# A change to a kernel

A Trainium2 kernel in Tile. Each change is traced through the code before it is run; then its result is given, and at the end why.

## The inputs

From the reference program:

~~~python
D_MODEL = 1024
BATCH = 1
SEQ = 256
DEPTH = 2
N_MIXERS = 2
N_REC_LAYERS = (DEPTH + 1) // 2
N_ATT_LAYERS = DEPTH // 2
EPS = 1e-6
D_RNN = D_MODEL
RG_BLOCKS = 4
RG_BW = D_RNN // RG_BLOCKS
CONV_W = 4
RG_C = 8.0
H_ATT = 16
D_QK = 64
D_V = 64
D_LAT = 128
H_IDX = 8
D_IDX = 64
TOPK_MAX = 256
Q_BLOCK = 128
ATT_SCALE = D_QK ** -0.5
IDX_W_SCALE = (H_IDX ** -0.5) * (D_IDX ** -0.5)
ATT_IN_SPLITS = [H_ATT * D_QK,
                 H_ATT * D_QK + D_LAT,
                 H_ATT * D_QK + D_LAT + H_IDX * D_IDX,
                 H_ATT * D_QK + D_LAT + H_IDX * D_IDX + D_IDX]
ATT_IN_DIM = ATT_IN_SPLITS[-1] + H_IDX
NUM_BUCKETS = 32
MAX_DISTANCE = 128
MAX_EXACT = NUM_BUCKETS // 2
D_FF = 4 * D_MODEL
DEPTH_2 = 1
GRID_W = 64
CTX_LEN = 256
D_BRANCH = D_MODEL // 2
NA_HEAD_DIM = 64
NA_HEADS = D_BRANCH // NA_HEAD_DIM
WIN_ROWS = 8
WIN_COLS = 16
Q_COLS = 16
BAND_COLS = min(Q_COLS + WIN_COLS, GRID_W)
SHORT_CONV_W = 3
CONF_CONV_W = 31
N_BRANCH = 3
NEG_INF = -1e30
def setup_inputs(seed=0):
    out = dict(first_inputs(seed))
    for name, value in second_inputs(seed + 1).items():
        if name != "x":
            out[name + "_2"] = value
    return out
def setup_inputs(seed=0):
    import zlib
    import numpy as np
    out = dict(_drawn_inputs(seed))
    spreads = {}
    factors = {'rec_b_a': 8.0,
     'rec_b_x': 8.0,
     'att_kv_norm_g': 7.488,
     'ctx_2': 2.742,
     'q_norm_g_2': 8.0,
     'k_norm_g_2': 8.0,
     'rpb_2': 52.912,
     'conv_conf_b_2': 8.0,
     'ln_conf_g_2': 5.851,
     'ln_conf_b_2': 25.811}
    for name, (base, spread) in spreads.items():
        noise = np.random.default_rng([zlib.crc32(name.encode()), seed]).standard_normal(out[name].shape)
        drawn = base * np.exp(spread * noise) if base else spread * noise
        out[name] = __import__('jax').numpy.asarray(drawn.astype(out[name].dtype))
    for name, factor in factors.items():
        out[name] = (out[name] * factor).astype(out[name].dtype)
    return out
~~~

## The kernel

This version passes the check below. Parts that the changes do not touch are left out, as marked.

~~~python
import math
from contextlib import ExitStack
import numpy as np
import concourse.bass as bass
import concourse.tile as tile
from concourse import mybir
from concourse._compat import with_exitstack
F32 = mybir.dt.float32
F32R = mybir.dt.float32r
BF = mybir.dt.bfloat16
AF = mybir.ActivationFunctionType
ALU = mybir.AluOpType
# ... lines 13 to 16 left out
P = 128
S = 256
# ... lines 19 to 30 left out
LOWEST = -3e38
# ... lines 32 to 76 left out
def _layout(i):
    i = {k: np.asarray(v) for k, v in i.items()}
# ... lines 79 to 95 left out
    a["vecs"] = np.concatenate([v[n] for n, _ in VEC_SPEC], axis=1)
# ... lines 97 to 112 left out
    a["w_att_ukv"] = st([i["att_w_uk"][0].transpose(2, 0, 1).reshape(P, D),
# ... lines 114 to 134 left out
    a["rpb"] = rp.reshape(8, 960)[:, ::-1]
    return {k: np.ascontiguousarray(x) for k, x in a.items()}
class _Ctx:
    pass
def _tile_stack(ctx, tc, ins, out):
    nc = tc.nc
    K = _Ctx()
# ... lines 142 to 148 stand in the diff
    act = ctx.enter_context(tc.tile_pool(name="act", bufs=1))
    sm = ctx.enter_context(tc.tile_pool(name="sm", bufs=4))
    psum = ctx.enter_context(tc.tile_pool(name="psum", bufs=4, space=PSUM))
    dram = ctx.enter_context(tc.tile_pool(name="dram", bufs=1, space=DRAM))
    def behind(later, earlier):
        tc.add_manual_dep(later.ins, earlier.ins.name,
                          mybir.DependencyInfo(mybir.DependencyClass.Sync, mybir.DependencyReason.DATA),
                          reason="load order")
    def ps(name, tag="ps"):
        return psum.tile([P, 512], F32, name=name, tag=tag)
# ... lines 159 to 170 left out
    def warm(n):
        for _ in range(n):
# ... lines 173 to 187 left out
    def wt_part(raw, hi, lo, src, sl):
        nc.sync.dma_start(raw[:, sl], src[:, sl])
        a = nc.scalar.activation(hi[:, sl], raw[:, sl], AF.Copy)
        wt.last = (nc.gpsimd if K.pool else nc.vector).tensor_sub(lo[:, sl], raw[:, sl], hi[:, sl].bitcast(F32))
        if K.pin:
            pin(a)
            pin(wt.last)
    def wt(src, k):
        raw, hi, lo = wt_tiles()
        wt_part(raw, hi, lo, src, slice(0, CH))
        return [h.rearrange("p (k c) -> p k c", k=k) for h in (hi, lo)]
    def mm3(o, w, x, first, last):
# ... lines 200 to 202 left out
        nc.tensor.matmul(o, wl, xh, start=False, stop=last)
    def prod_a(o, c, xT, nk=KT, k0=0, col=0):
        for k in range(nk):
            mm3(o, [h[:, k0 + k, col * P:(col + 1) * P] for h in c], xT[k], k == 0, k == nk - 1)
    def pair_a(b, src, j0, xT):
        for j in range(2):
            prod_a(b[:, j * S:(j + 1) * S], wt(src[j0 + j], KT), xT)
    def prod_b(o, c, k, half, xk, t, first, last):
        mm3(o, [h[:, t * P:(t + 1) * P] for h in xk], [h[:, k, half * 512:(half + 1) * 512] for h in c],
            first, last)
    def prod_rows(acc, src, k0, xk, first, last, order, late=False):
        c = [wt(src[k0 + k], 1) for k in range(2)]
        if late:
            for xi in range(2):
                for h, t in order:
                    for k in range(2):
                        for n, w in enumerate(c[k][:2 - xi]):
                            nc.tensor.matmul(acc[t][h], xk[k][xi][:, t * P:(t + 1) * P],
                                             w[:, 0, h * 512:(h + 1) * 512],
                                             start=first and xi + k + n == 0, stop=last and xi == 1 and k == 1)
            return
        for h, t in order:
            for k in range(2):
                prod_b(acc[t][h], c[k], 0, h, xk[k], t, first and k == 0, last and k == 1)
# ... lines 227 to 235 left out
    def tail_rows(acc, src, parts):
        c = [(wt(src[k0 + k], 1), xk[k]) for k0, xk in parts for k in range(2)]
# ... lines 238 to 240 left out
        K.tail = tail_chunks(acc, c, 1)
# ... lines 242 to 244 left out
        K.tail = K.tail[n:] if n else []
# ... lines 246 to 248 left out
    def rms_stat(src, scratch_name, power=neg_half, n=D):
        sq = sm.tile([P, D], F32, name="sq", tag="sq", bufs=1)
        s = sm.tile([P, 1], F32, name="ssq")
        nc.scalar.activation(sq[:, :n], src, AF.Square, accum_out=s)
        m = sm.tile([P, 1], F32, name="ms")
        nc.vector.tensor_scalar(m, s, 1.0 / n, EPS, op0=ALU.mult, op1=ALU.add)
        r = sm.tile([P, 1], F32, name="rstd")
        rms_stat.last = nc.gpsimd.tensor_tensor(r, m, power, op=ALU.pow)
        return r
    def transposed(src, gname, order, w_next, mid, end):
# ... lines 259 to 262 left out
        def turn(t, half):
            b = banks[t, half] = ps("xT_ps")
            for i in range(4):
                k = 4 * half + i
                m = turned(b[:, i * P:(i + 1) * P], src[t][:, k * P:(k + 1) * P])
                if i == 0:
                    pin(m)
# ... lines 270 to 326 left out
        for pr in range(KT // 2):
# ... lines 328 to 334 left out
        for pr, b in enumerate(banks):
# ... lines 336 to 355 left out
    def add_to_x(t, h):
        acc, scale = K.sums
# ... lines 358 to 366 left out
    def rec_layer():
        with tc.tile_pool(name="rec", bufs=2) as rp, tc.tile_pool(name="rec1", bufs=1) as r1:
            xT, first = transposed_first(xt, "mix0", ins["w_rec_in"][0], r1)
            def gate_constants():
# ... lines 371 to 388 left out
                s2 = r1.tile([P, 8], F32, name="sp_s2")
# ... lines 390 to 407 left out
            def phase1(n):
# ... lines 409 to 424 left out
                for j in range(2):
                    ct = 2 * n + j
                    nc.scalar.activation(xc[:, j], xr[:, j], AF.Identity, scale=vec("cw", 24 + ct),
                                         bias=vec("cb", ct))
# ... lines 429 to 443 left out
            def phase2(n):
# ... lines 445 to 457 left out
                for j in range(2):
                    ct = 2 * n + j
                    nc.scalar.activation(thr[:, j], pb[0][:, j * S:(j + 1) * S], AF.Tanh, scale=0.5,
                                         bias=hb[:, ct:ct + 1])
                    nc.scalar.activation(thi[:, j], pb[1][:, j * S:(j + 1) * S], AF.Tanh, scale=0.5,
                                         bias=hb[:, 8 + ct:9 + ct])
                    nc.scalar.activation(a[:, j], thr[:, j], AF.Exp, scale=sp4n[:, ct:ct + 1],
                                         bias=sp4n[:, ct:ct + 1])
                    nc.scalar.activation(tt[:, j], thr[:, j], AF.Tanh, scale=sp4[:, ct:ct + 1],
                                         bias=sp4[:, ct:ct + 1])
# ... lines 468 to 472 left out
                st["last"] = nc.vector.scalar_tensor_tensor(v[:, n], asq, 1.0, tt, op0=ALU.add, op1=ALU.mult)
# ... lines 474 to 516 left out
    def mlp(l, mt, hook):
        order = (1, 0) if l else (0, 1)
        w_up = ins[f"w_up{l}"]
        K.pin = True
        ws = [wt(w_up[0], KT)]
# ... lines 522 to 530 left out
        def up_early(xT):
            first.append(ps("up_ps"))
            up_half(xT, [len(first) - 1], range(4))
        xT = transposed(xt, f"mlp{l}", order, lambda: ws.append(wt(w_up[1], KT)), up_early, up_early)
        up_half(xT, range(2), range(4, KT))
        ws += [wt(w_up[2 + i], KT) for i in range(2)]
        K.pin = False
        sc = []
        for t in range(2):
# ... lines 540 to 542 left out
            sc.append(r2)
        acc = accs()
        def up(g):
# ... lines 546 to 551 left out
            if 0 < g < 15:
                b = ps("up_ps")
                for j in range(2):
                    prod_a(b[:, cols[j]], ws[2 + j] if g == 1 else wt(w_up[2 * g + j], KT), xT)
                K.last = nc.scalar.activation(r, b, AF.Relu)
                square(slice(0, 2 * S))
                return hi, lo
            for j in range(2):
                b = first[j] if g == 0 else ps("up_ps")
                if g:
                    prod_a(b[:, :S], wt(w_up[2 * g + j], KT), xT)
                K.last = nc.scalar.activation(r[:, cols[j]], b[:, :S], AF.Relu)
# ... lines 564 to 571 left out
        prev = None
        for g in range(16):
            cur = up(g)
            hook(g)
            if prev is not None and g < 15:
                down(g - 1, prev)
            if g < 15:
                prev = cur
        tail_rows(acc, ins[f"w_down{l}"], [(2 * g, [[m[:, k * S:(k + 1) * S] for m in hT] for k in range(2)])
                                          for g, hT in ((14, prev), (15, cur))])
        K.sums = acc, sc
    def att_layer():
        with tc.tile_pool(name="att", bufs=1) as a1, tc.tile_pool(name="att2", bufs=2) as a2:
            att_body(a1, a2)
    def att_body(a1, a2):
        K.pin = True
        c = [wt(ins["w_att_in"][0], 4)]
        cki = []
        def cki_rows(xT):
            if not cki:
                cki.append(ps("cki_ps"))
            t = len(cki) - 1
            o = cki[0][:, t * S:(t + 1) * S]
            for i in range(2):
                for k in range(KT):
                    xk = xT[k][i][:, t * P:(t + 1) * P]
                    for n, h in enumerate(c[k // 4][:2 - i]):
                        nc.tensor.matmul(o, xk, h[:, k % 4, :], start=i + k + n == 0, stop=i == 1 and k == KT - 1)
            cki.append(t)
        xT = transposed(xt, "mix1", (0, 1), lambda: c.append(wt(ins["w_att_in"][1], 4)), cki_rows, cki_rows)
        wq = [wt(ins["w_att_in"][2 + i], KT) for i in range(2)]
# ... lines 603 to 614 stand in the diff
        nc.vector.tensor_scalar(low[:, P:], noncausal, LOWEST, None, op0=ALU.mult)
        wis = []
        rB = row_bcast(rs, "rB")
        rB2 = rB[:, None, :].to_broadcast([P, 2, S])
        cks = []
        for t in range(2):
            v = a1.tile([P, 200], F32, name=f"cki{t}")
# ... lines 622 to 627 left out
            wis.append(w)
            cn = a2.tile([P, P], F32, name="cn")
            nc.vector.tensor_scalar(cn, v[:, :P], rc, None, op0=ALU.mult)
            cks.append((kk.rearrange("p a b -> p (a b)"), cn))
        K.pin = True
        wq += [wt(ins["w_att_in"][4 + i], KT) for i in range(2)]
        qiT = []
        def qi_pair(j, between=lambda: None):
            b = ps("qi_ps")
# ... lines 637 to 642 left out
            qiT.extend([q[:, 0], q[:, 1]])
        qi_pair(0)
        cT_ps = ps("cT_ps")
        def turn_c():
            for i in range(2):
                for t in range(2):
                    o = (1 - i) * S + t * P
                    m = turned(cT_ps[:, o:o + P], cks[t][i])
                    if i == 0 and t == 0:
                        tc.keep_in_program_order(m)
        kiT = a1.tile([P, S], F32, name="kiT")
        cTh = a1.tile([P, S], F32R, name="cTh")
# ... lines 655 to 663 stand in the diff
            pin(nc.scalar.activation(cTh, cT_ps[:, :S], AF.Copy, scale=vec("kvg")))
            pin(nc.vector.scalar_tensor_tensor(cTl, cT_ps[:, :S], vec("kvg"), cTh.bitcast(F32),
                                               op0=ALU.mult, op1=ALU.subtract))
            next_q()
        uk = wt(ins["w_att_ukv"][0], 1)
        qi_pair(1, turned_c)
        next_q()
        kT = []
        def k_part(j):
            b = ps("k_ps")
            for i in range(2):
                col = (2 * j + i) * P
                mm3(b[:, i * S:(i + 1) * S], [h[:, 0, col:col + P] for h in uk], (cTh, cTl), True, True)
            k = a1.tile([P, 2, S], F32, name=f"kT{j}")
            nc.scalar.activation(k.rearrange("p a b -> p (a b)"), b, AF.Copy)
            kT.extend([k[:, 0], k[:, 1]])
        vt = [a1.tile([P, D], F32, name=f"v{t}") for t in range(2)]
        def v_part(h):
            for t in range(2):
                b = ps("v_ps")
                mm3(b, [m[:, t * P:(t + 1) * P] for m in (cTh, cTl)],
                    [m[:, 0, h * 512:(h + 1) * 512] for m in uv], True, True)
                nc.scalar.activation(vt[t][:, h * 512:(h + 1) * 512], b, AF.Copy)
        for j in range(2):
            k_part(j)
        msk = []
        def scores(t):
            nk = P * (t + 1)
            sc = [a1.tile([P, nk], F32, name=f"score{t}_{i}") for i in range(2)]
            prev = low[:, S - nk:]
            hb = 512 // nk
            parts = []
            for g in range(8 // hb):
                b = ps("sc_ps")
                par, base = g % 2, (g // 2) * 2 * hb
                hl = [base + par + 2 * j for j in range(hb)]
                o = par * 64
                for j, h in enumerate(hl):
                    nc.tensor.matmul(b[:, j * nk:(j + 1) * nk], qiT[h // 2][o:o + 64, t * P:(t + 1) * P],
# ... lines 703 to 714 stand in the diff
                pin(nc.vector.max(out=mx, in_=sc[rd % 2]))
                pin(nc.vector.match_replace(out=sc[(rd + 1) % 2], in_to_replace=mx, in_values=sc[rd % 2],
                                            imm_value=TAKEN))
                yield
            m = a1.tile([P, nk], F32, name=f"msk{t}")
            if t:
                pin(nc.vector.tensor_scalar(m[:, :P], sc[0][:, :P], TAKEN_CUT, NEG, op0=ALU.is_gt, op1=ALU.mult))
            dg = a2.tile([P, P], F32, name="dg")
            pin(nc.vector.scalar_tensor_tensor(dg, sc[0][:, nk - P:], TAKEN_CUT, noncausal,
                                               op0=ALU.is_gt, op1=ALU.max))
            pin(nc.vector.tensor_scalar(m[:, nk - P:], dg, NEG, None, op0=ALU.mult))
            msk.append(m)
        qT = []
        def q_half(i):
            if i == len(qw):
                next_q()
            if i % 2 == 0:
                q_half.b = ps("q_ps", "acc")
            b = q_half.b
            j = i % 2
            prod_a(b[:, j * S:(j + 1) * S], qw[i], xT)
            if j:
                q = a1.tile([P, 2, S], F32, name=f"qT{i // 2}")
                m = nc.vector.scalar_tensor_tensor(q, b.rearrange("p (j s) -> p j s", j=2), 0.125, rB2,
                                                   op0=ALU.mult, op1=ALU.mult)
                if K.pin:
                    pin(m)
                qT.extend([q[:, 0], q[:, 1]])
        oTh = [a1.tile([P, 4, S], F32R, name=f"oT_hi{hf}") for hf in range(2)]
        oTl = [a1.tile([P, 4, S], F32R, name=f"oT_lo{hf}") for hf in range(2)]
        class Group:
            def __init__(self, hf, t):
                self.hf, self.t, self.o, self.left = hf, t, None, None
                self.den = a2.tile([P, 8], F32, name="den")
        def soft(gr, it0):
            hf, t = gr.hf, gr.t
            nk = P * (t + 1)
            hb = 512 // nk
            base = it0 * hb
            got = []
            for par in range(2):
                mb = a2.tile([P, hb, nk], F32, name="l_mb", tag="l_mb", bufs=4)
                a = tz[:, 8 * hf + base + par, :nk]
                nc.vector.tensor_tensor(mb, bass.AP(tensor=a.tensor, offset=a.offset + nk - 1,
                                                    ap=[a.ap[0], [2 * S, hb], [-1, nk]]),
                                        msk[t][:, None, :].to_broadcast([P, hb, nk]), op=ALU.add)
                got.append((ps("l_ps"), mb, [base + par + 2 * j for j in range(hb)]))
            for j in range(hb):
                for par in range(2):
                    o = 64 * par
                    b, _, hl = got[par]
                    hp = 4 * hf + hl[j] // 2
                    nc.tensor.matmul(b[:, j * nk:(j + 1) * nk], qT[hp][o:o + 64, t * P:(t + 1) * P],
                                     kT[hp][o:o + 64, :nk], start=True, stop=True)
            outs = []
            for b, mb, hl in got:
                mx = a2.tile([P, 4], F32, name="l_mx", bufs=4)
                sl = a2.tile([P, hb, nk], F32, name="l_s", tag="l_s", bufs=4)
                for j, h in enumerate(hl):
                    nc.vector.tensor_tensor_reduce(out=sl[:, j], in0=b[:, j * nk:(j + 1) * nk], in1=mb[:, j],
                                                   op0=ALU.add, op1=ALU.max, scale=1.0, scalar=LOWEST,
                                                   accum_out=mx[:, j:j + 1])
                nm = a2.tile([P, 4], F32, name="l_nm", bufs=4)
                nc.vector.tensor_scalar(nm[:, :hb], mx[:, :hb], -1.0, None, op0=ALU.mult)
                for j, h in enumerate(hl):
                    nc.scalar.activation(sl[:, j], sl[:, j], AF.Exp, bias=nm[:, j:j + 1],
                                         accum_out=gr.den[:, h:h + 1])
                outs.append((sl, hl))
            return outs
        def turn(gr, it, sl, hl):
            t = gr.t
            nk = P * (t + 1)
            pp = ps("pT_ps")
            for j in range(len(hl)):
                for kt in range(t + 1):
                    turned(pp[:, j * nk + kt * P:j * nk + (kt + 1) * P],
                           sl[:, j, kt * P:(kt + 1) * P])
            pT = a2.tile([P, len(hl), nk], F32, name="pT", tag="pT", bufs=3)
            with tc.high_priority(offset=QOFF):
                if it % 2:
                    nc.scalar.activation(pT.rearrange("p a b -> p (a b)"), pp, AF.Copy)
                else:
                    nc.vector.tensor_copy(pT.rearrange("p a b -> p (a b)"), pp)
            return pT
        def weigh(gr, it, sl, hl, pT):
            hf, t = gr.hf, gr.t
            if gr.o is None:
                gr.o = ps("o_ps")
            for j, h in enumerate(hl):
                c = hf * 512 + h * 64
                for kt in range(t + 1):
                    m = nc.tensor.matmul(gr.o[:, h * 64:(h + 1) * 64], pT[:, j, kt * P:(kt + 1) * P],
                                         vt[kt][:, c:c + 64], start=kt == 0, stop=kt == t)
                    if j == 0 and kt == 0:
                        tc.keep_in_program_order(m)
            gr.left -= 1
            if gr.left == 0:
                rd = a2.tile([P, 8], F32, name="rden")
                nc.vector.reciprocal(rd, gr.den)
                ob = a2.tile([P, 8, 64], F32, name="o_sb")
                nc.vector.tensor_mul(ob, gr.o.rearrange("p (h d) -> p h d", h=8),
                                     rd[:, :, None].to_broadcast([P, 8, 64]))
                gr.ob = ob
                done.append(gr)
        done = []
        def finish():
            while done:
                gr = done.pop(0)
                hf, t = gr.hf, gr.t
                oT_ps = ps("oT_ps")
                for j in range(4):
                    m = turned(oT_ps[:, j * P:(j + 1) * P],
                               gr.ob[:, 2 * j:2 * j + 2].rearrange("p h d -> p (h d)"))
# ... lines 828 to 833 left out
        def out_step(g, h, t):
            if not accl:
                accl.append(accs())
            if g not in oc:
                oc[g] = [wt(ins["w_att_o"][2 * g + k], 1) for k in range(2)]
            for k in range(2):
                kk = 2 * (g % 2) + k
                prod_b(accl[0][t][h], oc[g][k], 0, h, [m[g // 2][:, kk] for m in (oTh, oTl)], t,
                       g == 0 and k == 0, g == 3 and k == 1)
        def units(*fs):
            return [lambda f=f, a=a: f(*a) for f, *a in fs]
# ... lines 845 to 900 stand in the diff
        out_step(3, 1, 1)
        K.tail = tail_chunks(accl[0], [(oc[g][k], [m[1][:, 2 * (g % 2) + k] for m in (oTh, oTl)])
                                       for g in (2, 3) for k in range(2)], 0)
        K.sums = accl[0], None
    def t5_bias_rows(const):
        rb = const.tile([NBKT, 16], F32, name="rel_bias")
# ... lines 907 to 909 left out
        b = ps("t5_ps")
# ... lines 911 to 917 left out
    def ada_start():
        cond = vec("cond", 0, 16)
        th = sm.tile([P, 16], F32, name="silu_t", bufs=1)
        behind(nc.scalar.activation(th, cond, AF.Tanh, scale=0.5), wt.last)
        nc.vector.scalar_tensor_tensor(th, th, 1.0, cond, op0=ALU.add, op1=ALU.mult)
        nc.vector.tensor_scalar(th, th, 0.5, None, op0=ALU.mult)
        ada.update(sc=th, ad=const.tile([P, 16, 2], F32, name="ada"))
    def ada_steps(pool):
        rows = []
        yield
        for n in range(2):
            c = pool.tile([P, D], F32, name=f"ada_c{n}", bufs=1)
            behind(nc.gpsimd.dma_start(c, ins["crow"][n].to_broadcast([P, D])), K.last)
            th = pool.tile([P, D], F32, name="ada_t", bufs=1)
            behind(nc.scalar.activation(th, c, AF.Tanh, scale=0.5), K.last)
            nc.vector.scalar_tensor_tensor(c, th, 1.0, c, op0=ALU.add, op1=ALU.mult)
            rows.append(c)
        yield
        dot = pool.tile([P, 16, 2], F32, name="ada_dot", bufs=1)
        for j in range(16):
            raw = raw_tile(ins["w_adaT"][j])
            for n in range(2):
                with tc.high_priority(offset=-DOT):
                    nc.vector.tensor_tensor_reduce(out=th, in0=raw, in1=rows[n], op0=ALU.mult, op1=ALU.add,
                                                   scale=1.0, scalar=0.0, accum_out=dot[:, j, n:n + 1])
            if j < 15:
                yield
        nc.vector.scalar_tensor_tensor(ada["ad"], dot, 0.5, vec("bada", 0, 16)[:, :, None].to_broadcast([P, 16, 2]),
                                       op0=ALU.mult, op1=ALU.add)
        yield
    def gate_steps(b1):
# ... lines 949 to 952 left out
        for k in range(KT):
            yield
            nc.vector.scalar_tensor_tensor(acc, raw_tile(ins["w_adag"][k]), ada["sc"][:, 2 * k:2 * k + 1], acc,
                                           op0=ALU.mult, op1=ALU.add)
    def ada_vectors():
        ad = ada["ad"]
        mod = []
        for n in range(2):
            g = const.tile([P, 8], F32, name=f"mod_g{n}")
            nc.vector.scalar_tensor_tensor(g, ad[:, 8:16, n], 1.0, vec("ng", 0, 8), op0=ALU.add, op1=ALU.mult)
            sh = const.tile([P, 8], F32, name=f"mod_s{n}")
            nc.vector.tensor_copy(sh, ad[:, 0:8, n])
            mod.append((g, sh))
        return mod
    def modulated(src, mod, tiles, scratch):
        out_t = []
        for _ in modulated_steps(src, mod, tiles, scratch, out_t):
            pass
        return out_t
    def modulated_steps(src, mod, tiles, scratch, out_t):
        g, sh = mod
        for pr in range(KT // 2):
            b = ps("mT_ps")
            hi, lo = tiles(pr)
            f = scratch.tile([P, 2, S], F32, name="mod_f", tag="s2", bufs=8)
            for j in range(2):
                k = 2 * pr + j
                for t in range(2):
                    turned(b[:, j * S + t * P:j * S + (t + 1) * P], src[t][:, k * P:(k + 1) * P])
            for j in range(2):
                k = 2 * pr + j
                nc.scalar.activation(f[:, j], b[:, j * S:(j + 1) * S], AF.Identity, scale=g[:, k:k + 1],
                                     bias=sh[:, k:k + 1])
# ... lines 986 to 989 left out
    def block2_early(b1, b2, early):
        mod = ada_vectors()
        fgB = b1.tile([P, D], F32, name="fg_row", tag="yT_hi2")
        behind(nc.sync.dma_start(fgB, ins["fgrow"].to_broadcast([P, D])), K.last)
        win = b1.tile([P, 64], F32, name="win")
        behind(nc.sync.dma_start(win, ins["win"]), K.last)
# ... lines 996 to 998 left out
        for rl in range(2):
            behind(nc.sync.dma_start(nb[rl * 64:(rl + 1) * 64, :8 * NBH],
                                     bass.AP(tensor=rp.tensor, offset=rp.offset + 241 + rl * 64,
                                             ap=[[1, 64], [960, 8], [1, NBH]])), K.last)
        nc.vector.memset(nb[:, 8 * NBH:], 0.0)
        for q in range(4):
            sl = nb[:, q * 768:(q + 1) * 768].rearrange("p (a b) -> p a b", b=64)
            nc.vector.tensor_tensor(sl, sl, win[:, None, :].to_broadcast([P, 12, 64]), op=ALU.add)
        def nb_ap(t, h):
            o = h * NBH + 2 * t * 64
            a = nb[:, o:o + S]
            return bass.AP(tensor=a.tensor, offset=a.offset + S - 1,
                           ap=[a.ap[0], [8 * NBH - o, 2], [-1, S]])
        cx = []
        K.cx = []
# ... lines 1014 to 1026 left out
    def block2(b1, b2, early):
        hcT, nb_ap, win, fgB, shared, mod = early
# ... lines 1029 to 1068 left out
        def turn_mod(t):
            g, sh = mod[0]
            xm = K.cx[t][0]
            for half in range(2):
# ... lines 1073 to 1079 left out
                for i in range(4):
                    k = 4 * half + i
                    pin(nc.scalar.activation(f[:, i], b[:, i * P:(i + 1) * P], AF.Identity, scale=g[:, k:k + 1],
                                             bias=sh[:, k:k + 1]))
# ... lines 1084 to 1090 left out
        K.pin = True
# ... lines 1092 to 1098 left out
        K.pin = False
        for r in range(2):
            ctx_rows(r)()
        K.pin = True
# ... lines 1103 to 1112 left out
        K.pin = False
# ... lines 1114 to 1116 left out
            th = b2.tile(list(src.shape), F32, name=name, tag="s1", bufs=6)
# ... lines 1118 to 1120 left out
        def pair(src, i, ws=None):
            b = ps("z_ps", "acc")
            if ws is None:
# ... lines 1124 to 1142 left out
        def head_stat(b):
            sq = b2.tile([P, 8, 64], F32, name="hn_sq", tag="s2", bufs=8)
            nc.scalar.activation(sq.rearrange("p h d -> p (h d)"), b, AF.Square)
            s = b2.tile([P, 8], F32, name="hn_s")
            nc.vector.reduce_sum(s, sq, axis=AX.X)
            nc.vector.tensor_scalar(s, s, 1.0 / 64, EPS, op0=ALU.mult, op1=ALU.add)
            r = b2.tile([P, 8], F32, name="hn_r")
            nc.gpsimd.tensor_tensor(r, s, neg_half.to_broadcast([P, 8]), op=ALU.pow)
            return b, r
        def head_scale(br, dst, t, gcol):
            b, r = br
            n = b2.tile([P, 8, 64], F32, name="hn_n", tag="s2", bufs=8)
            with tc.issue_after(wt.last.ins):
                nc.vector.tensor_mul(n, b.rearrange("p (h d) -> p h d", h=8), r[:, :, None].to_broadcast([P, 8, 64]))
            return n, dst, t, gcol
        kcT = b1.tile([P, 4, S], F32, name="na_kcT")
        cu = []
        for j in range(4):
# ... lines 1161 to 1164 left out
            th = b2.tile([P, S], F32, name="cc_th", tag="s1", bufs=6)
            nc.scalar.activation(th, b[:, S:], AF.Tanh, scale=0.5)
            nc.vector.scalar_tensor_tensor(u[:, 15:15 + S], th, 1.0, b[:, :S], op0=ALU.add, op1=ALU.mult)
            cu.append(u)
            if j == 1:
                with tc.issue_after(wt.last.ins):
                    stats = [head_stat(kctx[t]) for t in range(2)]
            if j == 2:
                ns = [head_scale(stats[t], kcT, t, vec("kg")) for t in range(2)]
        cc = []
        def conv_steps():
            for j in range(4):
                u = cu[j]
                a = b1.tile([P, S], F32, name=f"cc_a{j}")
                yield nc.vector.tensor_scalar(a, u[:, :S], hw[:, j:j + 1], vec("ccb", j), op0=ALU.mult, op1=ALU.add)
                for k in range(1, 31):
                    t = nc.vector.scalar_tensor_tensor(a, u[:, k:k + S], hw[:, 4 * k + j:4 * k + j + 1], a,
                                                       op0=ALU.mult, op1=ALU.add)
                    if k == 30:
                        cc.append(a)
                    yield t
        conv = conv_steps()
        def taps_on(n, after):
            for i in range(n):
                t = next(conv, None)
                if t is not None:
                    behind(t, after)
        def head_T(n, dst, t, gcol):
            tp = ps("hn_ps")
            for j in range(4):
                turned(tp[:, j * P:(j + 1) * P], n[:, 2 * j:2 * j + 2].rearrange("p h d -> p (h d)"))
            nc.scalar.activation(dst[:, :, t * P:(t + 1) * P], tp.rearrange("p (j s) -> p j s", j=4), AF.Copy,
                                 scale=gcol)
        kT = b1.tile([P, 4, S], F32, name="na_kT")
        qT = b1.tile([P, 4, S], F32, name="na_qT")
# ... lines 1200 to 1203 left out
        ns += [head_scale(stats[t], kT, t, vec("kg")) for t in range(2)]
        bk = [banks("acc"), banks("ps")]
        for r in range(4):
            w = wt(ins["w_qkvz"][4 + r], 2)
            proj_rows(bk[1], w, r, hcT)
            proj_rows(bk[0], w, r, hT)
            taps_on(5, wt.last)
            head_T(*ns[r])
        vv = []
        for s in (0, 1):
            for t in range(2):
                v = b1.tile([P, 512], F32, name=f"na_v{s}{t}")
                nc.scalar.activation(v, bk[s][t], AF.Copy)
                vv.append(v)
        bk = [banks("acc")]
        for r in range(4):
            proj_rows(bk[0], wt(ins["w_qkvz"][8 + r], 2), r, hT)
            taps_on(5, wt.last)
        stats = [head_stat(bk[0][t]) for t in range(2)]
        ns = [head_scale(stats[t], qT, t, qgs) for t in range(2)]
        csz = []
        for i in range(2):
            b = pair(ins["w_cc"], 4 + i)
            th = shared(6 + i, F32, f"cc_z{i}")
            thf = th.rearrange("p a b -> p (a b)")
            nc.scalar.activation(thf, b, AF.Tanh, scale=0.5)
            nc.vector.scalar_tensor_tensor(thf, thf, 1.0, b, op0=ALU.add, op1=ALU.mult)
            csz += [th[:, 0], th[:, 1]]
# ... lines 1232 to 1254 stand in the diff
                turned(pp[:, kt * P:(kt + 1) * P], s[:, kt * P:(kt + 1) * P])
            pT = b2.tile([P, 4, P], F32, name="na_p", tag="s2", bufs=8)
            pf = pT.rearrange("p a b -> p (a b)")
            if h % 2:
                nc.scalar.activation(pf, pp, AF.Copy)
            else:
                nc.vector.tensor_copy(pf, pp)
            return pT
        def na_weigh(t, h, pT):
            if h == 0:
                ops.append(ps("na_o"))
            o_ps = ops[t]
            for kt in range(4):
                m = nc.tensor.matmul(o_ps[:, h * 64:(h + 1) * 64], pT[:, kt], vv[kt][:, h * 64:(h + 1) * 64],
                                     start=kt == 0, stop=kt == 3)
                if kt == 0:
                    tc.keep_in_program_order(m)
            if h == 7:
                rd = b2.tile([P, 8], F32, name="na_rd")
                nc.vector.reciprocal(rd, dens[t])
                ob = b1.tile([P, 8, 64], F32, name=f"na_ob{t}")
                nc.vector.tensor_mul(ob, o_ps.rearrange("p (h d) -> p h d", h=8),
                                     rd[:, :, None].to_broadcast([P, 8, 64]))
                obs.append(ob)
        by = {}
        def bb_first(j):
            b = pair(ins["w_bb"], 2 * j)
            cg = b2.tile([P, S], F32, name="bb_cg", tag="s1", bufs=6)
            nc.scalar.activation(cg, b[:, :S], AF.Copy)
            u = b2.tile([P, S + 2], F32, name="bb_u", tag="s1", bufs=6)
# ... lines 1285 to 1287 left out
            y = b2.tile([P, S], F32, name="bb_y", tag="s1", bufs=6)
            nc.vector.tensor_scalar(y, u[:, :S], vec("csw", j), None, op0=ALU.mult)
            for k in range(1, 3):
                nc.vector.scalar_tensor_tensor(y, u[:, k:k + S], vec("csw", 4 * k + j), y, op0=ALU.mult, op1=ALU.add)
# ... lines 1292 to 1300 left out
        def na_z():
            bk = [banks("acc")]
            for r in range(4):
                proj_rows(bk[0], wt(ins["w_qkvz"][12 + r], 2), r, hT)
            for t in range(2):
                th = b2.tile([P, 512], F32, name="na_z", tag="s2", bufs=8)
                nc.scalar.activation(th, bk[0][t], AF.Tanh, scale=0.5)
                nc.vector.scalar_tensor_tensor(th, th, 1.0, bk[0][t], op0=ALU.add, op1=ALU.mult)
                zz.append(th)
        gts = []
        def gate_pair(i):
            if i == 6:
                gate_pair.late = b1.tile([P, 6, 2, S], F32, name="gates_late", tag="nb")
            b = pair(ins["w_gate"], i)
            th = shared(i, F32, f"gate{i}") if i < 6 else gate_pair.late[:, i - 6]
            nc.scalar.activation(th.rearrange("p a b -> p (a b)"), b, AF.Tanh, scale=0.5)
            gts.append(th)
        fill = []
# ... lines 1319 to 1336 stand in the diff
            pass
        for t in range(2):
            obf = obs[t].rearrange("p h d -> p (h d)")
            nc.vector.scalar_tensor_tensor(obf, obf, 0.5, zz[t], op0=ALU.mult, op1=ALU.mult)
            tp = ps("na_oT")
            for j in range(4):
# ... lines 1343 to 1346 left out
        for h in range(2):
            b = ps("gate_ps")
            nc.tensor.matmul(b, half, ada["gate"][:, h * 512:(h + 1) * 512], start=True, stop=True)
            nc.scalar.activation(gate[:, h * 512:(h + 1) * 512], b, AF.Copy)
        b = ps("mu_ps")
        for j in range(4):
            nc.tensor.matmul(b[:, :S], ones, cc[j], start=j == 0, stop=j == 3)
        bv = ps("var_ps")
        for j in range(4):
            nc.vector.tensor_sub(cc[j], cc[j], b[:, :S])
            sq = b2.tile([P, S], F32, name="cc_sq", tag="s1", bufs=6)
# ... lines 1358 to 1363 left out
        nc.vector.tensor_scalar(va, va, EPS, None, op0=ALU.add)
# ... lines 1365 to 1370 left out
        for j in range(4):
            nc.vector.tensor_mul(cc[j], cc[j], rB)
            th = b2.tile([P, S], F32, name="cc_th", tag="s1", bufs=6)
            nc.scalar.activation(th, cc[j], AF.Tanh, scale=hl[:, j:j + 1], bias=hl[:, 4 + j:5 + j])
            nc.vector.tensor_scalar(cc[j], cc[j], vec("lng", j), vec("lnb", j), op0=ALU.mult, op1=ALU.add)
            nc.vector.scalar_tensor_tensor(th, th, 1.0, cc[j], op0=ALU.add, op1=ALU.mult)
# ... lines 1377 to 1381 left out
        for hf in range(2):
            ms = [b1.tile([P, 2, S], F32, name=f"m{jp}", tag=("na_v10", "na_v11", "na_v00", "na_v01")[2 * hf + jp]) for jp in range(2)]
            for br in range(3):
                for jp in range(2):
                    c = wt(ins["w_bout"][2 * (3 * hf + br) + jp], 4)
                    b = ps("mg_ps")
# ... lines 1388 to 1395 left out
                    nc.vector.scalar_tensor_tensor(dst, g, 1.0, bv, op0=ALU.add, op1=ALU.mult)
# ... lines 1397 to 1403 left out
        for h in range(2):
            for t in range(2):
                sl = slice(h * 512, (h + 1) * 512)
                f = b2.tile([P, 512], F32, name="fin", tag="s2", bufs=8)
# ... lines 1408 to 1411 left out
    with tc.tile_pool(name="mlp0", bufs=2) as mp:
        ada_start()
        def hook0(g):
            if g == 0:
                K.steps = ada_steps(mp)
            if g == 2:
                K.t5_rows = t5_bias_rows(mp)
                K.noncausal = const.tile([P, P], F32, name="noncausal")
                behind(nc.gpsimd.dma_start(K.noncausal, ins["noncausal"]), K.last)
# ... lines 1421 to 1425 left out
    with tc.tile_pool(name="blk", bufs=1) as b1, tc.tile_pool(name="blk2", bufs=2) as b2:
        early = []
        def hook1(g):
            if g == 3:
                K.gen = block2_early(b1, b2, early)
# ... lines 1431 to 1435 left out
        mlp(1, lambda name, dt: b2.tile([P, 2 * S], dt, name=name, tag="s2", bufs=8), hook1)
        block2(b1, b2, early[0])
# ... lines 1438 to 1440 left out
def kernel(**inputs):
# ... lines 1442 to 1444 left out
    arrays, ins = {}, {}
    for name, a in _layout(inputs).items():
        arrays[f"in_{name}_dram"] = a
        ins[name] = nc.dram_tensor(f"in_{name}_dram", a.shape, mybir.dt.from_np(a.dtype),
                                   kind="ExternalInput").ap()
# ... lines 1450 to 1454 left out
~~~

## The check

Each version is built for the chip and then run in the instruction-level simulator with its race detector on. The run must end, and the outputs must be finite and agree with the reference within bounds. A version can fail by a data race, a semaphore race, a deadlock, NaN or inf, wrong values, a read of memory that it has not written, or a refusal by the build. The simulator fills memory that was never written with NaN and refuses most reads of bytes that still belong to an earlier tile. Tile gives a tile its slot at its first write; tiles of one tag take their slots in the order in which the code first writes them, while other ready work may be reordered; a deadlock over slots is found when the kernel is built. The race detector takes semaphore waits and drains, with what follows from them, as order. Queue order serves between TensorE's matmuls and transposes, except in the row-tile case below; on another engine it does not order a compute instruction's write after an earlier compute instruction's read, whatever the distance. It also counts as data races, when nothing orders them, two engines on one PSUM bank and 32-partition quadrant, reads included; two matmuls from different row tiles of one tiling mode into one bank and quadrant; and two Pool instructions in which different Q7 cores both read or both write the same 16 partitions, the cores being counted from each operand's start partition. A wait on an engine's compute instruction covers its earlier compute instructions. Most reads of SBUF or PSUM bytes last written under another tensor's name are refused, padding included.

## Change 1, to the kernel above

~~~diff
--- before.py
+++ after.py
@@ -142,7 +142,6 @@
     K.sums = None
     K.pin = True
     K.pool = False
-    K.raised = 0
     pin = tc.keep_in_program_order
     const = ctx.enter_context(tc.tile_pool(name="const", bufs=1))
     wp = ctx.enter_context(tc.tile_pool(name="wp", bufs=3))
@@ -603,12 +602,14 @@
         K.pin = False
         rs = [rms_stat(xt[t], "r") for t in range(2)]
         b = cki[0]
+        tz_after = wt.last
         tz = a1.tile([P, 16, S], F32, name="tz")
-        def load_tz(qs, after):
-            for q in qs:
-                behind(nc.gpsimd.dma_start(tz[:, 4 * q:4 * q + 4],
+        def load_tz(after):
+            for q in range(4):
+                behind(nc.scalar.dma_start(tz[:, 4 * q:4 * q + 4],
                                            bass.AP(tensor=K.t5_rows.tensor, offset=K.t5_rows.offset + 1 + 4 * q * TZW,
                                                    ap=[[1, P], [TZW, 4], [1, S]])), after)
+        load_tz(tz_after)
         noncausal = K.noncausal
         low = a1.tile([P, S], F32, name="low")
         nc.vector.memset(low[:, :P], 0.0)
@@ -655,9 +656,7 @@
         cTl = a1.tile([P, S], F32R, name="cTl")
         qw = []
         def next_q():
-            K.pool = len(qw) in (2, 3)
             qw.append(wt(ins["w_att_in"][6 + len(qw)], KT))
-            K.pool = False
         def turned_c():
             turn_c()
             pin(nc.scalar.activation(kiT, cT_ps[:, S:], AF.Copy))
@@ -703,12 +702,11 @@
                                      kiT[o:o + 64, :nk], start=True, stop=True)
                 r = a2.tile([P, 512], F32, name="sc_r")
                 rl = nc.scalar.activation(r, b, AF.Relu)
-                if t == 0:
-                    load_tz((2 * g, 2 * g + 1), rl)
                 for j, h in enumerate(hl):
-                    pin(nc.vector.scalar_tensor_tensor(sc[0], r[:, j * nk:(j + 1) * nk], wis[t][:, h:h + 1], prev,
+                    m = pin(nc.vector.scalar_tensor_tensor(sc[0], r[:, j * nk:(j + 1) * nk], wis[t][:, h:h + 1], prev,
                                                        op0=ALU.mult, op1=ALU.add))
                     prev = sc[0]
+                    K.scored = m
                 yield
             for rd in range(8):
                 mx = a2.tile([P, 8], F32, name="top8")
@@ -845,56 +843,55 @@
         def run(steps, n=1):
             for _ in range(n):
                 next(steps, None)
-        s0, s1 = scores(0), scores(1)
-        run(s0, 2)
-        next_q()
-        for _ in range(4):
-            run(s1)
-            run(s0)
-        q_half(0)
-        next_q()
-        run(s0)
-        run(s1)
-        K.pool = True
-        uv = wt(ins["w_att_ukv"][1], 1)
-        K.pool = False
-        run(s0)
-        run(s1)
-        q_half(1)
-        for _ in range(2):
-            run(s0)
-            run(s1)
-        run(s0)
-        q_half(2)
-        q_half(3)
-        v_part(0)
-        next_q()
-        run(s1, 5)
-        K.pin = False
-        plan = {1: units((q_half, 4)), 2: units((k_part, 2), (k_part, 3)), 3: units((q_half, 5)),
-                4: units((v_part, 1)), 6: units((q_half, 6)), 7: units((q_half, 7))}
-        for n in range(4):
-            plan[9 + n] = units(*[(out_step, n // 2, n % 2, t) for t in range(2)])
-        plan[13] = units(*[(out_step, 2, h, 1) for h in range(2)])
         items = []
         for hf, t in ((0, 0), (0, 1), (1, 1), (1, 0)):
             gr = Group(hf, t)
             gr.left = 4 if t else 2
-            items += [(gr, it) for it in range(gr.left)]
-        pend = []
-        for n in range(0, 14, 2):
-            cur = []
-            if n < 12:
-                gr, it = items[n]
-                cur = [(gr, it + i, *sh) for i, sh in enumerate(soft(gr, it))]
+            items += [(gr, it) for it in range(0, gr.left, 2)]
+        def soft_pair(m):
+            gr, it = items[m]
+            return [(gr, it + i, *sh) for i, sh in enumerate(soft(gr, it))]
+        def pooled(f):
+            K.pool = True
+            f()
+            behind(wt.last, K.scored)
+            K.pool = False
+        uv = []
+        s0, s1 = scores(0), scores(1)
+        run(s0, 2)
+        next_q()
+        run(s1, 2)
+        q_half(0)
+        run(s1, 2)
+        q_half(1)
+        pooled(lambda: uv.extend(wt(ins["w_att_ukv"][1], 1)))
+        run(s0, 5)
+        pooled(next_q)
+        q_half(2)
+        run(s0, 4)
+        v_part(0)
+        q_half(3)
+        pooled(next_q)
+        pend = soft_pair(0)
+        run(s1, 4)
+        k_part(2)
+        q_half(4)
+        pooled(next_q)
+        run(s1, 5)
+        K.pin = False
+        fills = [units(), units((q_half, 5)), units((k_part, 3)), units((q_half, 6)), units((q_half, 7)),
+                 units((v_part, 1)), units()]
+        o = [(out_step, g, h, t) for g in range(2) for h in range(2) for t in range(2)]
+        fills += [units(*o[:2]), units(*o[2:4]), units(*o[4:6]), units(*o[6:]),
+                  units((out_step, 2, 0, 1), (out_step, 2, 1, 1))]
+        for m in range(6):
+            cur = soft_pair(m + 1) if m < 5 else []
             for i in range(2):
-                if pend:
-                    pT = turn(*pend[i])
-                for f in plan.get(n + i, ()):
+                pT = turn(*pend[i])
+                for f in fills[2 * m + i]:
                     f()
                 finish()
-                if pend:
-                    weigh(*pend[i], pT)
+                weigh(*pend[i], pT)
             pend = cur
         out_step(3, 0, 1)
         finish()
@@ -1232,23 +1229,28 @@
             head_T(*ns[i])
             taps_on(5, wt.last)
         obs, ops, dens = [], [], []
-        def na_soft(t, h):
-            if h == 0:
+        def na_soft(t, pr):
+            if pr == 0:
                 dens.append(b2.tile([P, 8], F32, name="na_den"))
-            o, pr = 64 * (h % 2), h // 2
-            b = ps("na_l")
-            q = qT[o:o + 64, pr, t * P:(t + 1) * P]
-            nc.tensor.matmul(b[:, :S], q, kT[o:o + 64, pr], start=True, stop=True)
-            nc.tensor.matmul(b[:, S:], q, kcT[o:o + 64, pr], start=True, stop=True)
-            mx = b2.tile([P, 1], F32, name="na_mx")
-            s = b2.tile([P, 512], F32, name="na_s", tag="s2", bufs=8)
-            nc.vector.tensor_tensor_reduce(out=s.rearrange("p (a b) -> p a b", a=2),
-                                           in0=b.rearrange("p (a b) -> p a b", a=2), in1=nb_ap(t, h),
-                                           op0=ALU.add, op1=ALU.max, scale=1.0, scalar=LOWEST, accum_out=mx)
-            nm = b2.tile([P, 1], F32, name="na_nm")
-            nc.vector.tensor_scalar(nm, mx, -1.0, None, op0=ALU.mult)
-            na_soft.last = nc.scalar.activation(s, s, AF.Exp, bias=nm, accum_out=dens[t][:, h:h + 1])
-            return s
+            bs = [ps("na_l") for _ in range(2)]
+            for c, keys in enumerate((kT, kcT)):
+                for par in range(2):
+                    o = 64 * par
+                    nc.tensor.matmul(bs[par][:, c * S:(c + 1) * S], qT[o:o + 64, pr, t * P:(t + 1) * P],
+                                     keys[o:o + 64, pr], start=True, stop=True)
+            got = []
+            for par, b in enumerate(bs):
+                h = 2 * pr + par
+                mx = b2.tile([P, 1], F32, name="na_mx")
+                s = b2.tile([P, 512], F32, name="na_s", tag="s2", bufs=8)
+                nc.vector.tensor_tensor_reduce(out=s.rearrange("p (a b) -> p a b", a=2),
+                                               in0=b.rearrange("p (a b) -> p a b", a=2), in1=nb_ap(t, h),
+                                               op0=ALU.add, op1=ALU.max, scale=1.0, scalar=LOWEST, accum_out=mx)
+                nm = b2.tile([P, 1], F32, name="na_nm")
+                nc.vector.tensor_scalar(nm, mx, -1.0, None, op0=ALU.mult)
+                e = nc.scalar.activation(s, s, AF.Exp, bias=nm, accum_out=dens[t][:, h:h + 1])
+                got.append((t, h, s, e))
+            return got
         def na_turn(s, h):
             pp = ps("na_pT")
             for kt in range(4):
@@ -1319,18 +1321,16 @@
         for j in range(4):
             fill += [lambda j=j: bb_first(j), lambda j=j: bb_second(j)]
         fill += [lambda i=i: gate_pair(i) for i in range(6)] + [na_z]
-        items = [(t, h) for t in range(2) for h in range(8)]
-        pend = None
-        for t, h in items:
-            s = na_soft(t, h)
-            if pend is not None:
-                pT = na_turn(pend[2], pend[1])
+        pend = []
+        for n in range(9):
+            cur = na_soft(n // 4, n % 4) if n < 8 else []
+            for t, h, s, e in pend:
+                pT = na_turn(s, h)
                 if fill:
                     fill.pop(0)()
-                na_weigh(*pend[:2], pT)
-                taps_on(5, na_soft.last)
-            pend = (t, h, s)
-        na_weigh(*pend[:2], na_turn(pend[2], pend[1]))
+                na_weigh(t, h, pT)
+                taps_on(5, e)
+            pend = cur
         for f in fill:
             f()
         for _ in conv:
~~~

### Trace

1. The diff in order, without judgement.
 - Hunk 1 drops `K.raised = 0`.
 - Hunk 2 loads `tz` ([P, 16, S] F32, pool `a1`) at once, by four `nc.scalar.dma_start`, each behind `tz_after = wt.last`.
 - Hunk 3 takes the `K.pool` switch out of `next_q`.
 - Hunk 4 drops the tz load inside `scores(0)`, and sets `m = pin(...)` and `K.scored = m`.
 - Hunk 5 rewrites the attention schedule: weight slots, tags `ps`, `acc`, `l_s`, `l_mb`, `den`, and lists `qT`, `kT`, `msk`, `uv`.
 - Hunk 6 makes `na_soft` handle two heads with two `ps` banks and two `s2` tiles.
 - Hunk 7 rewrites the neighbourhood loop around it.

2. Hunk 1. The printed lines hold no read of `K.raised`. Lines left out could hold one; no printed line supports that.

3. Hunk 2. Each DMA writes `tz[:, 4*q:4*q+4]`, q = 0..3, so all 16 heads are covered, as the old calls with (0,1) and (2,3) covered them. The source is F32 rows of 256 with 128 overlapping starts; a source may repeat bytes. There is no cast and no accumulate, so the ACT queue is legal: the Trainium skill's DMA page ties only those features to GpSimd. Each run is 1 KiB, and 128 × 4 runs over 16 engines make 32 per engine, far below 65,535. Could `tz` be read before it lands? The reader in `soft` builds its AP from `a = tz[:, 8 * hf + base + par, :nk]` on the same tensor, so Tile records the read after the write. For t = 1, head offset base + par with stride 2*S and count 2 stays inside the head range: base 4, par 1 gives heads 5 and 7. `wt.last` exists already, since `wq` was loaded just before, so the edge points backwards. Closed.

4. Hunk 4 and the new edge. `behind` reads `earlier.ins.name`, so `K.scored` must be an instruction, and `m = pin(...)` takes it from what `tc.keep_in_program_order` returns. In `turn` of `transposed` the code stores the instruction first and then pins it: `m = turned(...)`, then `pin(m)`. No printed line uses pin's return value. If it returned None, `behind(wt.last, K.scored)` would fail while building. Nothing printed settles this, so it stays a residual risk rather than a finding.

5. Generator counts. `scores(0)` has nk = 128, hb = 4, so two group yields, eight round yields and a final part: 11 calls. The new calls are 2 + 5 + 4 = 11. `scores(1)` has nk = 256, hb = 2, so 4 + 8 + 1 = 13; the new calls are 2 + 2 + 4 + 5 = 13. Both masks are made, `msk[0]` first. `K.scored` is set before the first `pooled`, after all four groups of s1. The Pool subtraction waits for a VectorE step already emitted, and that step reads `r`, `wis` and `sc`, never a later weight. No cycle comes from the edge.

6. Weight order. `turned_c` and the call after `qi_pair(1, ...)` give q0 and q1; `uk` is live. The new code then takes q2, uv, q3, q4, q5. `wt_tiles` is left out, so the slot count is not visible; test three, the tightest count suggested by `wp` with bufs=3. q2 needs q0's slot, freed by the matmuls of `q_half(0)`, which need neither q2 nor a later pinned vector step: they write a fresh `acc` bank. uv needs q1's slot; `q_half(1)` is written before it. q3 needs q2's slot, with uk, uv and q2 held; `q_half(2)` is written after q3 but reads only q2 and xT, and PE work is free to go ahead. q4 needs q3's slot, freed by `q_half(3)`, which is before it; q5 needs q4's, freed by `q_half(4)`. q6 comes in `q_half(6)`, where `i == len(qw)` is 6 == 6, after `k_part(3)` has freed uk; q7 likewise. No closed circle among these weights even with three.

7. Is q2, now subtracted on VectorE instead of Pool and pinned, able to block its own release? `q_half(0)` ends on a matmul; the vector product comes only when `j` is 1. q0's release needs no vector step behind q2. Closed.

8. Attention pairs. `items` holds one pair for (0,0), two for (0,1), two for (1,1) and one for (1,0): six. Every pair is weighed twice, so `left` 2 or 4 reaches zero exactly.
 - `soft_pair(0)`: t = 0, heads 0..7, qT[0..3] and kT[0..3]. `q_half(3)` and `k_part(1)` precede it, and `msk[0]` exists.
 - m = 0 emits `soft_pair(1)` with `msk[1]`, ready after `run(s1, 5)`.
 - m = 2 emits `soft_pair(3)` with qT[4], qT[5]: `q_half(5)` is in fills[1]; `k_part(2)` is earlier.
 - m = 3 emits `soft_pair(4)` with qT and kT 6, 7: fills[3], fills[4] and fills[2].
 - The weigh at position 6 needs the second half of `vt`: `v_part(1)` is in fills[5].
 `uv.extend(wt(...))` supplies [hi, lo] before `v_part(0)`.

9. Output steps. `fills` has 7 + 5 = 12 entries, indices 0 to 11. Group (0,1) finishes weighing at position 5, and `finish()` writes its `oT` at position 6; `out_step` for g = 0 starts in fills[7]. Group (1,1) finishes at position 9, is turned at 10, and fills[11] uses it. Group (1,0) finishes at 11 and the closing `finish()` precedes the tail. `accs` comes only after `q_half(7)`, so `acc` is free.

10. Slots of the pair loop. `l_s` and `l_mb` have four bufs: two for the pending pair and two for the current. `den` has two; group three's first Exp waits for group one's reciprocal after position 1, emitted earlier. In `ps`, the held `o_ps`, two `l_ps` and one `pT_ps` make four. The `l_ps` banks are freed by vector reductions that need no further bank, so transposes, fills and `oT_ps` can follow.

11. Row tiles. In `na_soft`, par 0 uses partitions 0..63 and par 1 uses 64..127: different row tiles, which the PSUM page of the Trainium skill forbids in one bank at once. Each writes its own `bs[par]`, so a bank sees only one row tile between its readers. The two column halves start their own groups, but neither accumulates afterwards, so clearing bits loses nothing.

12. Tiles in hunks 6 and 7. Live `s2` tiles: two pending, two current, one or two `na_p`, within eight. `na_z` adds two, but it is fill 14, popped at n = 8 when `cur` is empty. `bb_second` is left out, so its use of `s2` is not counted. `na_mx` and `na_nm` have two bufs, and each is read soon by its own pair. In `ps`: o_ps, two na_l, one na_pT, that is four, and the na_l banks are freed by reductions alone. At t = 1 head 0, the second `na_o` waits only on readers already in order.

13. Loop counts. n = 0..7 covers t = n // 4 and pr = n % 4, and n = 8 drains. Sixteen turns face fifteen fills, guarded by `if fill`. `taps_on(5, e)` names an Exp already emitted; any leftover taps would drain in `for _ in conv`. Head 7 still makes `ob` in order.

14. Weighing. Every consumer has its producer earlier, and no slot circle appears. The riskiest new access is the early ACT-queue write of `tz`, closed by the tracked read `a = tz[:, 8 * hf + base + par, :nk]`. Among the remaining doubts are pin's return value, a builder fault if it is None, and the unseen weight-slot count. The forecast is a pass.

Verdict before the run: it passes the check (chance of passing: 74 in 100).

### Result

The version passed the check. It also gave the right result on a Trainium2 chip.

## Why change 1 passed

A near version read memory that it had not written, or went out of bounds:

~~~text
RuntimeError: Attempt to read data for sbuf tensor oT_hi0_3406 (id: 559) accessed memory that's potentially conflicting with
  - xc0_249 (line 421, id: 36)
~~~

From that version to this one:

~~~diff
--- before.py
+++ after.py
@@ -875,15 +875,14 @@
         pend = soft_pair(0)
         run(s1, 4)
-        for j in range(2, 4):
-            k_part(j)
-        v_part(1)
+        k_part(2)
         q_half(4)
         pooled(next_q)
         run(s1, 5)
         K.pin = False
-        fills = [units(), units((q_half, 5)), units(), units((q_half, 6)), units((q_half, 7)), units()]
+        fills = [units(), units((q_half, 5)), units((k_part, 3)), units((q_half, 6)), units((q_half, 7)),
+                 units((v_part, 1)), units()]
         o = [(out_step, g, h, t) for g in range(2) for h in range(2) for t in range(2)]
         fills += [units(*o[:2]), units(*o[2:4]), units(*o[4:6]), units(*o[6:]),
-                  units(), units((out_step, 2, 0, 1), (out_step, 2, 1, 1))]
+                  units((out_step, 2, 0, 1), (out_step, 2, 1, 1))]
         for m in range(6):
             cur = soft_pair(m + 1) if m < 5 else []
~~~

The place that could most easily have broken is the first output product in the pair loop. In each trip the order is `turn`, then the fills, then `finish()`, then `weigh`. Group (0,1) owns positions 2 to 5, so its last `weigh` at position 5 appends it to `done`, and only `finish()` at position 6, after `fills[6]`, turns it into `oT`.

In the near version `fills` began with six entries, so `units(*o[:2])` stood at index 6. That called `out_step(0, 0, 1)`, whose `prod_b` reads the t = 1 columns of `oTh[0]`, before the `finish()` that produces them. No earlier write exists for Tile to order it after. The message fits: `oT_hi0` is read where the bytes still belong to `xc0`; the t = 0 half had been produced at position 2.

The passing version has seven leading entries, ending in `units((v_part, 1)), units()]`. `fills[6]` is empty, and output starts at index 7. Group (1,1) ends at position 9, is finished at 10 and is first read in `fills[11]`, as in the near version.

The code decides the order; the check's rule on bytes of an earlier tile makes it a refusal. The lines of `finish` that store `oT` are left out, so the exact pairing is likely.

The trace in hindsight. Step 9 decided it: it counted "position 5", "position 6" and `fills[7]`, all right on recount. It did not spell out that fills run before `finish()`, which makes index 6 one too early. Step 14 instead ranked the `tz` load as riskiest; the near run points at the output steps.

The 11 and 13 generator calls, 12 fill entries and 15 fills against 16 turns recount correctly. The pass settles for this build step 4's doubt on pin's return value and the slot doubts of steps 6 and 12, which rested on the unseen `wt_tiles` and `bb_second`. Step 2 also rested on left-out lines.

To carry over. When a change rebuilds a software-pipelined schedule from positional lists, count for each filler the position where its input is produced, including whether fillers run before or after the producer within that trip; Tile cannot order a read after a write the code issues later.
